# A change to a kernel

A Trainium2 kernel in Tile for eight cores. Each change is traced through the code before it is run; then its result is given, and at the end why.

## The inputs

From the reference program:

~~~python
D_MODEL = 1024
BATCH = 1
SEQ = 1024
DEPTH = 1
D_ATT = D_MODEL // 2
D_SSM = D_MODEL - D_ATT
HEAD_DIM = 64
ATT_HEADS = D_ATT // HEAD_DIM
ATT_KV_HEADS = 2
GQA = ATT_HEADS // ATT_KV_HEADS
KV_DIM = ATT_KV_HEADS * HEAD_DIM
L_CMP = 32
CMP_STRIDE = 16
L_SLC = 64
TOP_N = 8
WIN = 256
QBLK = 128
FORCE_SCORE = 1.0e4
NEG_INF = -1.0e30
SSM_HEAD_DIM = 64
SSM_HEADS = D_SSM // SSM_HEAD_DIM
SSM_GROUPS = 2
HEADS_PER_GROUP = SSM_HEADS // SSM_GROUPS
D_STATE = 128
CONV_W = 4
SSD_CHUNK = 128
D_CONV = D_SSM + 2 * SSM_GROUPS * D_STATE
N_EGROUPS = 4
EXPERTS_PER_GROUP = 4
N_EXPERTS = N_EGROUPS * EXPERTS_PER_GROUP
TOP_K_INNER = 2
D_EXPERT = 256
SPLIT_SIZES = (D_ATT, KV_DIM, KV_DIM, KV_DIM, KV_DIM, KV_DIM, KV_DIM, ATT_HEADS * 3, D_SSM, D_CONV, SSM_HEADS)
D_IN = sum(SPLIT_SIZES)
EPS = 1e-6
kernel_name = "nsa_ssd_hymba_hiermoe_trunk"
~~~

The reference program's inputs, by name, type and shape, before any split over the cores:

~~~text
x: bfloat16 [1, 1024, 1024]
attn_norm_w: bfloat16 [1, 1024]
w_in: bfloat16 [1, 1024, 2848]
q_norm_w: bfloat16 [1, 64]
k_norm_w: bfloat16 [1, 3, 64]
cmp_pe: bfloat16 [1, 2, 32, 64]
cmp_w1: bfloat16 [1, 2, 2048, 64]
cmp_w2: bfloat16 [1, 2, 64, 64]
attn_out_norm_w: bfloat16 [1, 512]
conv_w: bfloat16 [1, 4, 1024]
conv_b: bfloat16 [1, 1024]
dt_bias: bfloat16 [1, 8]
A_log: bfloat16 [1, 8]
D_skip: bfloat16 [1, 8]
ssm_norm_w: bfloat16 [1, 512]
w_out: bfloat16 [1, 1024, 1024]
ffn_norm_w: bfloat16 [1, 1024]
router_g_w: bfloat16 [1, 1024, 4]
router_g_b: bfloat16 [1, 4]
router_e_w: bfloat16 [1, 1024, 16]
router_e_b: bfloat16 [1, 16]
w_gate: bfloat16 [1, 16, 1024, 256]
w_up: bfloat16 [1, 16, 1024, 256]
w_down: bfloat16 [1, 16, 256, 1024]
~~~

## The kernel

This version passes the check below. Parts that the changes do not touch are left out, as marked.

~~~python
import numpy as np
from concourse import mybir
import concourse.bass as bass
F32 = mybir.dt.float32
BF = mybir.dt.bfloat16
H = mybir.dt.float16
AF = mybir.ActivationFunctionType
ALU = mybir.AluOpType
AX = mybir.AxisListType
GROUPS = [list(range(8))]
EPS = 1e-6
NEG = -60000.0
def input_shard_spec():
    ax = ("core_a", "core_b", "hbm")
    return {
        "w_gate": (None, ax, None, None),
        "w_up": (None, ax, None, None),
        "w_down": (None, ax, None, None),
    }
def _tables():
    slopes = np.exp2(-8.0 * (np.arange(8) + 1) / 8).astype(np.float32)
    p = np.arange(128)
# ... lines 23 to 62 left out
    st[:, 256:768] = np.tile(Mc.T, (1, 4))
    st[:, 768:896] = Wm
    st[:, 896:1408] = np.tile(Wm.T, (1, 4))
# ... lines 66 to 72 left out
def kernel(tc, ins, outs):
    nc = tc.nc
    V, S, G, T, SP = nc.vector, nc.scalar, nc.gpsimd, nc.tensor, nc.sync
# ... lines 76 to 80 left out
    with es:
        P0 = es.enter_context(tc.tile_pool(name="p0", bufs=1))
        pw = es.enter_context(tc.tile_pool(name="pw", bufs=2, space=bass.MemoryType.PSUM))
        pt = es.enter_context(tc.tile_pool(name="pt", bufs=1, space=bass.MemoryType.PSUM))
        pm = es.enter_context(tc.tile_pool(name="pm", bufs=1, space=bass.MemoryType.PSUM))
        px = es.enter_context(tc.tile_pool(name="px", bufs=2, space=bass.MemoryType.PSUM))
        po = es.enter_context(tc.tile_pool(name="po", bufs=2, space=bass.MemoryType.PSUM))
        es2 = es.enter_context(ExitStack())
        P1 = es2.enter_context(tc.tile_pool(name="p1", bufs=1))
        SC = es2.enter_context(tc.tile_pool(name="sc", bufs=2))
        es3 = ExitStack()
        PA = es3.enter_context(tc.tile_pool(name="pa", bufs=1, side="right"))
        cur = [P1]
        def sb(shape, dt, name, pool=None):
            return (pool or cur[0]).tile(shape, dt, name=name)
        def psw():
            return pw.tile([128, 512], F32, name="psw", tag="w")
        def pst():
            return pt.tile([128, 1024], H, name="pst", tag="t")
        def psm():
            return pm.tile([128, 512], F32, name="psm", tag="m")
        def psmt():
            return pm.tile([128, 1024], H, name="psmt", tag="m")
        def psx():
            return px.tile([128, 512], F32, name="psx", tag="x")
        def psxt():
            return px.tile([128, 1024], H, name="psxt", tag="x")
        def pso():
            return po.tile([128, 512], F32, name="pso", tag="o")
        def mm(out, l, r, start, stop, skip=False):
            return T.matmul(out, l, r, start=start, stop=stop, skip_group_check=skip)
# ... lines 112 to 123 left out
        W = sb([128, 8, 2848], BF, "W", PA)
# ... lines 125 to 140 left out
        QA = [sb([128, 4, 128], H, f"QA{g}") for g in range(2)]
        QAw = [sb([128, 4, 128], H, f"QAw{g}") for g in range(2)]
        mnd = [sb([128, 8, 105], H, f"mnd{i}") for i in range(2)]
# ... lines 144 to 172 left out
        KW = sb([128, 10, 514], H, "KW")
        G.memset(KW[:, 0:2, :], 0.0)
        ident = st[:, 0:128]
        Mc, McT, Wm, WmT = st[:, 128:256], st[:, 256:768], st[:, 768:896], st[:, 896:1408]
        tri, iota1 = stf[:, 0:128], stf[:, 264:392]
# ... lines 178 to 181 left out
        ones = sb([128, 128], F32, "ones", P0)
        V.memset(ones[:], 1.0)
        rs_n = [0]
        def rstd(ssq, n, rows, cols):
            rs_n[0] += 1
            t = sb([rows, cols], F32, f"rs{rs_n[0]}")
            V.tensor_scalar(t[:], ssq, 1.0 / n, EPS, ALU.mult, ALU.add)
            r = sb([rows, cols], F32, f"rr{rs_n[0]}")
            G.tensor_tensor(r[:], t[:], mhalf[0:rows, 0:cols], ALU.pow)
            return r
        def acc(ka, tile_ap):
            return (
                lambda g: ka[:, g, :],
                lambda g: tile_ap[:, g * 128:(g + 1) * 128],
                lambda g: tile_ap[:, 256 + g * 65:321 + g * 65],
                lambda g: tile_ap[:, 386 + g * 64:450 + g * 64],
            )
        mallw = sb([128, 8], F32, "mallw")
        malls = sb([128, 8], F32, "malls")
        m3 = sb([128, 8, 3], F32, "m3")
        def wm(h):
            g, hh = h // 4, h % 4
            ps = psx()
            mm(ps[:, 0:256], QAw[g][:, hh, :], KAw[:, 0:2, g, :], True, False, True)
            mm(ps[:, 256:384], QAw[g][:, hh, :], KAw[:, 2, g, :], False, False, True)
            mm(ps[:, 0:128], ident, Wm, False, False, True)
            mm(ps[:, 256:384], ident, Mc, False, True, True)
            V.tensor_reduce(mallw[:, h:h + 1], ps[:, 0:384], AX.X, ALU.max)
        def sel_units(g):
            def own():
                ps = psx()
                for hh in range(4):
                    mm(ps[:, hh * 128:(hh + 1) * 128], QA[g][:, hh, :], KAo[:, g, :], hh == 0, False, True)
                    mm(ps[:, hh * 128:(hh + 1) * 128], ident, Mc, False, hh == 3, True)
                V.tensor_reduce(m3[:, 4 * g:4 * g + 4, 2], ps[:].rearrange("p (h t) -> p h t", h=4), AX.X, ALU.max)
            def unit(hh, hf):
                ps = psx()
                mm(ps[:], QA[g][:, hh, :], KAs[:, 4 * hf:4 * hf + 4, g, :], True, True)
                V.tensor_reduce(m3[:, 4 * g + hh, hf:hf + 1], ps[:], AX.X, ALU.max)
            return [own] + [lambda hh=hh, hf=hf: unit(hh, hf) for hh in range(4) for hf in range(2)]
        def sel_max_done(g):
            V.tensor_reduce(malls[:, 4 * g:4 * g + 4], m3[:, 4 * g:4 * g + 4, :], AX.X, ALU.max)
        def put_max(Qa, mall, md, g):
            V.tensor_scalar(md[:, 4 * g:4 * g + 4, 96], mall[:, 4 * g:4 * g + 4], -1.0, None, ALU.mult)
            mf = md[:].rearrange("p h s -> p (h s)")
            ps = pst()
            for hh in range(4):
                h = 4 * g + hh
                T.transpose(ps[0:104, hh * 128:(hh + 1) * 128], mf[:, h * 104:h * 104 + 104], ident)
            S.copy(Qa[g][96:104], ps[96:104, 0:512].rearrange("p (h t) -> p h t", h=4))
        def steps(Qa, slots, mask_k, g):
            O = []
            pTs = {}
            def score(si):
                ka, kb = slots[si][0:2]
                p2 = psw()
                mk = mask_k.get(si)
                mm(p2[:], ka(g), Qa[g][:], True, False)
                mm(p2[:], kb(g), QB[:, 4 * g:4 * g + 4, :], False, mk is None)
                if mk is not None:
                    mm(p2[:], ident, mk, False, True)
                pTs[si] = SC.tile([128, 4, 128], H, name="pT", tag="pT", bufs=4)
                S.activation(pTs[si][:].rearrange("p h t -> p (h t)"), p2[:], AF.Exp)
            def value(si):
                if si == 0:
                    O.append(pso())
                vv, vl = slots[si][2:4]
                for hh in range(4):
                    mm(O[0][:, hh * 65:hh * 65 + 65], pTs[si][:, hh, :], vv(g), si == 0 and hh == 0, False, True)
                    mm(O[0][:, hh * 65:hh * 65 + 64], pTs[si][:, hh, :], vl(g), False, si == len(slots) - 1 and hh == 3, True)
            n = len(slots)
            out = [lambda: score(0)]
            for si in range(n):
                if si + 1 < n:
                    out.append(lambda si=si: score(si + 1))
                out.append(lambda si=si: value(si))
            def norm(nm, gi, first=False):
                cf = sb([128, 4], F32, f"cf{nm}{g}")
                ov = O[0][:, 0:260].rearrange("p (h e) -> p h e", e=65)
                V.reciprocal(cf[:], ov[:, :, 64])
                V.tensor_tensor(cf[:], cf[:], gt[:, 4 * g:4 * g + 4, gi], ALU.mult)
                tmp = SC.tile([128, 4, 64], F32, name="otmp", tag="otmp")
                if first:
                    return V.tensor_tensor(oat[:, 4 * g:4 * g + 4, :], ov[:, :, 0:64], cf[:].unsqueeze(2).to_broadcast([128, 4, 64]), ALU.mult)
                V.tensor_tensor(tmp[:], ov[:, :, 0:64], cf[:].unsqueeze(2).to_broadcast([128, 4, 64]), ALU.mult)
                V.tensor_add(oat[:, 4 * g:4 * g + 4, :], oat[:, 4 * g:4 * g + 4, :], tmp[:])
            return out, norm
        def merge(a, b):
            i = j = 0
            while i < len(a) or j < len(b):
                if j >= len(b) or (i < len(a) and i * len(b) <= j * len(a)):
                    a[i]()
                    i += 1
                else:
                    b[j]()
                    j += 1
        with tc.manual_schedule(engines={mybir.EngineType.PE, mybir.EngineType.DVE, mybir.EngineType.Activation, mybir.EngineType.Pool}):
# ... lines 279 to 283 left out
            uT = sb([128, 2, 8, 148], H, "uT", PA)
            def n1(xin, rows, nm):
                sq = SC.tile([128, 1024], BF, name="sq", tag="big")
                ss = sb([rows, 1], F32, "ss" + nm)
                S.activation(sq[0:rows, :], xin, AF.Square, accum_out=ss[:])
                u = SC.tile([128, 1024], F32, name="u32", tag="big2")
                V.tensor_tensor(u[0:rows, :], xin, nw[0:rows, :], ALU.mult)
                return u, rstd(ss[:], 1024, rows, 1)
            def n2h(u, r, rows):
                uh = SC.tile([128, 1024], H, name="uh", tag="uh")
                S.activation(uh[0:rows, :], u[0:rows, :], AF.Copy, scale=r[:, 0:1])
                return uh
            def n2l(u, r, rows, uh):
                ul = SC.tile([128, 1024], H, name="ul", tag="ul")
                V.scalar_tensor_tensor(ul[0:rows, :], u[0:rows, :], r[:, 0:1], uh[0:rows, :], ALU.mult, ALU.subtract)
                return ul
            def uT_own(i, t):
                ps = psxt()
                for k in range(8):
                    T.transpose(ps[:, k * 128:(k + 1) * 128], t[:, k * 128:(k + 1) * 128], ident)
                (V.tensor_copy if i == 0 else S.copy)(uT[:, i, :, 3:131], ps[:].rearrange("p (k t) -> p k t", k=8))
            def uT_halo(i, t):
                ps = psxt()
                for k in range(8):
                    T.transpose(ps[:, k * 20:k * 20 + 19], t[0:19, k * 128:(k + 1) * 128], ident[0:19, 0:19])
                pv = ps[:, 0:160].rearrange("p (k t) -> p k t", k=8)
                V.tensor_copy(uT[:, i, :, 0:3], pv[:, :, 0:3])
                V.tensor_copy(uT[:, i, :, 131:147], pv[:, :, 3:19])
# ... lines 312 to 329 left out
            sqk = SC.tile([128, 512], F32, name="sqk", tag="big")
# ... lines 331 to 333 left out
            kn = SC.tile([128, 4, 64], F32, name="kn", tag="kn")
            V.tensor_tensor(kn[:].rearrange("p (s g) d -> p s g d", s=2), kv4[:, :, 0:2, :], qkw[:, 128:256].rearrange("p (s d) -> p s d", s=2).unsqueeze(2).to_broadcast([128, 2, 2, 64]), ALU.mult)
            rk = rstd(ss[:, 8:12], 64, 128, 4)
            pp = px.tile([128, 1024], BF, name="ppe", tag="x")
# ... lines 338 to 350 left out
            def kcbuild(kv):
                for g in range(2):
                    for hf in range(2):
                        src = kc32[kv][:, g, 16 * hf:16 * hf + 128].rearrange("p (n l) -> p l n", l=16)
                        dh = kcb[kv][:, 16 * hf:16 * hf + 16, 8 * g:8 * g + 8]
                        (S.copy if kv else V.tensor_copy)(dh, src)
                        V.tensor_sub(kcb[kv][:, 16 * hf:16 * hf + 16, 16 + 8 * g:24 + 8 * g], src, dh)
# ... lines 358 to 360 left out
            def qmm(i):
                for k in range(8):
                    mm(psq[:], uT[:, i, k, 3:131], W[:, k, 0:512], k == 0 and i == 0, k == 7 and i == 1)
            qmm(0)
            knw = SC.tile([128, 4, 64], F32, name="knw", tag="kn")
# ... lines 366 to 371 left out
            for kv in range(2):
                ps2 = psx()
                for l in range(32):
                    mm(ps2[0:64, 0:33], w1[:, kv, l, :], kcb[kv][:, l, :], l == 0, l == 31)
                hps.append(ps2)
            qmm(1)
            def hfin(kv):
# ... lines 379 to 381 left out
                hx = sb([64, 16], F32, f"hx{kv}")
                V.scalar_tensor_tensor(hx[:], hp[:, 0:16], hp[:, 32:33], hp[:, 16:32], ALU.add, ALU.add)
                th = sb([64, 16], F32, f"th{kv}")
                S.activation(th[:], hx[:], AF.Tanh, scale=0.5)
                V.scalar_tensor_tensor(th[:], th[:], 1.0, hx[:], ALU.add, ALU.mult)
                h2 = sb([64, 2, 16], H, f"h2{kv}")
                V.tensor_scalar(h2[:, 0, :], th[:], 0.5, None, ALU.mult)
# ... lines 389 to 395 left out
            for j in range(4):
                T.transpose(psT[:, j * 128:(j + 1) * 128], ksrc[:, j].rearrange("p a d -> p (a d)"), ident)
            for s, pay in ((1, payw), (0, pays)):
                V.tensor_copy(pay[:, 0:256], psT[:, s * 256:(s + 1) * 256])
# ... lines 400 to 403 left out
            KS = sb([128, 8, 514], H, "KS")
            def ag_k(dst, pay, stm):
                with tc.collective(replica_groups=GROUPS, shared_outs=[dst], sems=1, stream=stm) as cc:
                    inc = cc.remote_dma_broadcast_einops(dst, pay[:], remote_sem=cc.sems[0], repeat="R p f -> S p R f")
                    cc.wait_inc(cc.sems[0], inc, acquire=[dst])
            ag_k(KW[:, 2:10, :], payw, "kw")
            KL = sb([128, 2, 514], H, "KL")
            SP.dma_start(out=KL[:], in_=KW[:, bass.ds(pid, 2), :])
            psc = psx()
            for kv in range(2):
                for g in range(2):
                    for i in range(2):
                        lo = kv * 128 + g * 64
                        mm(psc[0:8, lo:lo + 64], hid[kv][:, i, 8 * g:8 * g + 8], w2[:, kv, :], lo == 0 and i == 0, lo == 192 and i == 1, True)
            ck = sb([8, 256], F32, "ck")
            S.copy(ck[:], psc[0:8, 0:256])
            csq = sb([8, 128], F32, "csq")
            V.tensor_mul(csq[:], ck[:, 0:128], ck[:, 0:128])
            css = sb([8, 2], F32, "css")
            V.tensor_reduce(css[:], csq[:].rearrange("p (g d) -> p g d", g=2), AX.X, ALU.add)
            cr = rstd(css[:], 64, 8, 2)
            psg = psm()
            for k in range(8):
                for i in range(2):
                    mm(psg[:, 0:24], uT[:, i, k, 3:131], W[:, k, 1280:1304], k == 0 and i == 0, False, True)
                    mm(psg[:, 24:32], uT[:, i, k, 3:131], W[:, k, 2840:2848], False, k == 7 and i == 1, True)
            sqq = SC.tile([128, 512], F32, name="sqq", tag="big")
            S.activation(sqq[:, 0:512], psq[:], AF.Square)
            V.tensor_reduce(ss[:, 0:8], sqq[:, 0:512].rearrange("p (h d) -> p h d", h=8), AX.X, ALU.add)
            qw8 = sb([128, 64], F32, "qw8")
            V.tensor_scalar(qw8[:], qkw[:, 0:64], 0.125, None, ALU.mult)
            rq = rstd(ss[:, 0:8], 64, 128, 8)
            qn = SC.tile([128, 8, 64], F32, name="qn", tag="qn")
            V.tensor_tensor(qn[:], psq[:].rearrange("p (h d) -> p h d", h=8), qw8[:].unsqueeze(1).to_broadcast([128, 8, 64]), ALU.mult)
            gt = sb([128, 8, 3], F32, "gt")
            S.activation(gt[:], psg[:, 0:24].rearrange("p (h c) -> p h c", h=8), AF.Tanh, scale=0.5)
            V.tensor_scalar(gt[:], gt[:], 0.5, 0.5, ALU.mult, ALU.add)
            dtr = sb([128, 8], F32, "dtr")
            V.tensor_tensor(dtr[:], psg[:, 24:32], sv[:, 0:8], ALU.add)
            xa = sb([128, 8, 128], F32, "xa")
            xc = sb([128, 8, 131], F32, "xc")
            def xbc(grp):
                ps = psw()
                first, last = True, grp[-1]
                for a, ii in enumerate(grp):
                    for k in range(8):
                        for i in range(2):
                            mm(ps[:, a * 131:(a + 1) * 131], W[:, k, 1816 + 128 * ii:1944 + 128 * ii], uT[:, i, k, 0:131], first, ii == last and k == 7 and i == 1, True)
                            first = False
                S.copy(xc[:, grp[0]:last + 1, :], ps[:, 0:131 * len(grp)].rearrange("p (a t) -> p a t", t=131))
            def conv_v(grp):
                V.tensor_scalar(xc[:, grp[0]:grp[-1] + 1, 0:3], xc[:, grp[0]:grp[-1] + 1, 0:3], tab[:, 56:57], None, ALU.mult)
                for ii in grp:
                    S.activation(xa[:, ii, :], xc[:, ii, 0:128], AF.Identity, bias=cw[:, 4, ii:ii + 1], scale=cw[:, 0, ii:ii + 1])
                for j in range(1, 4):
                    for ii in grp:
                        V.scalar_tensor_tensor(xa[:, ii, :], xc[:, ii, j:j + 128], cw[:, j, ii:ii + 1], xa[:, ii, :], ALU.mult, ALU.add)
            def conv_g(lo):
                V.tensor_scalar(xc[:, lo:lo + 2, 0:3], xc[:, lo:lo + 2, 0:3], tab[:, 56:57], None, ALU.mult)
                ctmp = SC.tile([128, 2, 128], F32, name="ctmp", tag="ctmp", bufs=1)
                for j in range(4):
                    wj = cw[:, j, lo:lo + 2].unsqueeze(2).to_broadcast([128, 2, 128])
                    G.tensor_tensor((ctmp if j else xa[:, lo:lo + 2])[:], xc[:, lo:lo + 2, j:j + 128], wj, ALU.mult)
                    G.tensor_tensor(xa[:, lo:lo + 2], xa[:, lo:lo + 2], cw[:, 4, lo:lo + 2].unsqueeze(2).to_broadcast([128, 2, 128]) if j == 0 else ctmp[:], ALU.add)
            xbc((0, 1, 2))
            ckn = sb([8, 2, 64], F32, "ckn")
# ... lines 470 to 479 left out
            for i in range(6):
                T.transpose(ps[:, i * 8:i * 8 + 8], csrc[:, i].rearrange("p g d -> p (g d)"), ident[0:8, 0:8])
            pc = sb([128, 48], H, "pc")
            V.tensor_copy(pc[:], ps[:, 0:48])
# ... lines 484 to 487 left out
            qnw = SC.tile([128, 8, 64], F32, name="qnw", tag="qn")
# ... lines 489 to 492 left out
            pp = pm.tile([128, 1024], BF, name="pcw", tag="m")
            T.transpose(pp[:, 0:40], cw_r[:], identb[0:40, 0:40])
            cw = sb([128, 5, 8], F32, "cw")
            V.tensor_scalar(cw[:], pp[:, 0:40].rearrange("p (j i) -> p j i", j=5), 0.5, None, ALU.mult)
            dt = sb([128, 8], F32, "dt")
            S.activation(dt[:], dtr[:], AF.Softplus)
            An = sb([128, 8], F32, "An")
            S.activation(An[:], sv[:, 8:16], AF.Exp)
            G.tensor_copy(KAo[0:64], pays[0:64, 0:256].rearrange("p (g t) -> p g t", g=2))
            G.tensor_copy(KAw[0:64, 2], payw[0:64, 0:256].rearrange("p (g t) -> p g t", g=2))
# ... lines 503 to 515 left out
            xbc((3, 4, 5))
            conv_v((0, 1, 2))
            conv_g(4)
            QB = sb([128, 8, 128], H, "QB")
            ps = pst()
            for h in range(8):
                T.transpose(ps[:, h * 128:(h + 1) * 128], qsrc[:, h].rearrange("p a d -> p (a d)"), ident)
            pv = ps[:].rearrange("p (h t) -> p h t", h=8)
            S.copy(QB[:], pv)
            for hf in range(2):
                G.tensor_copy(KAs[0:64, 4 * hf:4 * hf + 4], KS[0:64, 4 * hf:4 * hf + 4, 0:256].rearrange("p s (g t) -> p s g t", g=2))
            for g in range(2):
                V.tensor_copy(QAw[g][0:64], QB[64:128, 4 * g:4 * g + 4])
            kcv = kcg[:].rearrange("p r (a n) -> p r a n", a=6)
            psS = psx()
            for h in range(8):
                g = h // 4
                mm(psS[:, h * 64:(h + 1) * 64], QB[:, h, :], kcv[:, :, g, :], h == 0, False, True)
                mm(psS[:, h * 64:(h + 1) * 64], QB[:, h, :], kcv[:, :, 2 + g, :], False, False, True)
            mm(psS[:], ident, tabh[:], False, True, True)
            wslots = [acc(KAw[:, 0], KL[:, 0, :]), acc(KAw[:, 1], KL[:, 1, :]), acc(KAw[:, 2], payw[:])]
            sslots = [acc(KAs[:, r], KS[:, r, :]) for r in range(8)] + [acc(KAo, pays)]
            w0, wn0 = steps(QAw, wslots, {0: WmT, 2: McT}, 0)
            w1_, wn1 = steps(QAw, wslots, {0: WmT, 2: McT}, 1)
            sc3 = psS[:].rearrange("p (h n) -> p h n", h=8)
            mc = sb([128, 8], F32, "mc")
            V.tensor_reduce(mc[:], sc3, AX.X, ALU.max)
            V.tensor_scalar(mc[:], mc[:], -30000.0, None, ALU.max)
            sc2 = SC.tile([128, 8, 64], F32, name="sc2", tag="sc")
            V.tensor_tensor(sc2[:], sc3, mc[:].unsqueeze(2).to_broadcast([128, 8, 64]), ALU.subtract)
            ec = SC.tile([128, 8, 64], F32, name="ec", tag="ec")
            S.activation(ec[:], sc2[:], AF.Exp)
            xbc((6, 7))
            for g in range(2):
                S.copy(QA[g][0:64], QB[64:128, 4 * g:4 * g + 4])
            conv_g(6)
            pdm = pso()
            def dummy(n):
                for i in range(n):
                    mm(pdm[:], wrm[:, 0:128], wrm[:], True, True)
            dummy(4)
            wm(0)
            dummy(4)
            sm = sb([128, 8], F32, "sm")
            V.tensor_reduce(sm[:], ec[:], AX.X, ALU.add)
            V.tensor_scalar(sm[:], sm[:], 1e-30, None, ALU.max)
            V.reciprocal(sm[:], sm[:])
            pcm = SC.tile([128, 8, 64], F32, name="pcm", tag="ec")
            V.tensor_tensor(pcm[:], ec[:], sm[:].unsqueeze(2).to_broadcast([128, 8, 64]), ALU.mult)
            wm(1)
            dummy(6)
            pch = sb([128, 8, 64], H, "pch")
            S.copy(pch[:], pcm[:])
            imp = sb([128, 2, 64], F32, "imp")
            V.tensor_reduce(imp[:], pcm[:].rearrange("p (g h) n -> p g n h", g=2), AX.X, ALU.add)
            i4 = imp[:].rearrange("p g (j a) -> p g j a", a=4)
            sco = sb([128, 2, 16], F32, "sco")
            V.tensor_reduce(sco[:], i4, AX.X, ALU.add)
            V.scalar_tensor_tensor(sco[:], i4[:, :, :, 3], -0.5, sco[:], ALU.mult, ALU.add)
            V.scalar_tensor_tensor(sco[:, :, 1:16], i4[:, :, 0:15, 3], 0.5, sco[:, :, 1:16], ALU.mult, ALU.add)
            V.tensor_tensor(sco[:], sco[:], tab[:, 0:16].unsqueeze(1).to_broadcast([128, 2, 16]), ALU.mult)
            V.tensor_tensor(sco[:], sco[:], tab[:, 16:32].unsqueeze(1).to_broadcast([128, 2, 16]), ALU.add)
            mx8 = sb([128, 2, 8], F32, "mx8")
            bsrc = sb([128, 2, 80], H, "bsrc")
            V.memset(bsrc[:], 0.0)
            slm = sb([128, 2, 16], F32, "slm")
            for g in range(2):
                V.max(mx8[:, g, :], sco[:, g, :])
                V.scalar_tensor_tensor(slm[:, g, :], sco[:, g, :], mx8[:, g, 7:8], tab[:, 32:48], ALU.is_ge, ALU.mult)
            V.tensor_scalar(bsrc[:, :, 64:80], slm[:], -NEG, NEG, ALU.mult, ALU.add)
            conv_v((3,))
            a = sb([128, 8], F32, "a")
            V.scalar_tensor_tensor(a[:], dt[:], -1.0, An[:], ALU.mult, ALU.mult)
            psa = psm()
            mm(psa[:, 0:8], tri, a[:], True, False, True)
            mm(psa[:, 8:16], ones[:], a[:], False, True, True)
            acs = sb([128, 16], F32, "acs")
            V.tensor_copy(acs[:], psa[:, 0:16])
            nacs = sb([128, 8], F32, "nacs")
            V.tensor_scalar(nacs[:], acs[:, 0:8], -1.0, None, ALU.mult)
            dec = sb([128, 8], F32, "dec")
            V.tensor_sub(dec[:], acs[:, 8:16], acs[:, 0:8])
            S.activation(dec[:], dec[:], AF.Exp)
            ein = sb([128, 8], F32, "ein")
            S.activation(ein[:], acs[:, 0:8], AF.Exp)
            zs = sb([128, 512], F32, "zs")
            psz = psm()
            def zmm(k):
                for i in range(2):
                    mm(psz[:], uT[:, i, k, 3:131], W[:, k, 1304:1816], k == 0 and i == 0, k == 7 and i == 1)
            def z_fin():
                S.activation(zs[:], psz[:], AF.Tanh, scale=0.5)
                V.scalar_tensor_tensor(zs[:], zs[:], 1.0, psz[:], ALU.add, ALU.mult)
            wm(2)
            for k in range(4):
                zmm(k)
            wm(3)
            for k in range(4, 8):
                zmm(k)
            psb = pst()
            for g in range(2):
                T.transpose(psb[0:80, g * 128:(g + 1) * 128], bsrc[:, g, :], ident)
            for g in range(2):
                V.tensor_copy(QA[g][64:80], psb[64:80, g * 128:(g + 1) * 128].unsqueeze(1).to_broadcast([16, 4, 128]))
            put_max(QAw, mallw, mnd[0], 0)
            xb = sb([128, 8, 128], H, "xb")
            xbl = sb([128, 4, 128], H, "xbl")
            def x_act():
                xth = SC.tile([128, 1024], F32, name="xth", tag="big2")
                xaf = xa[:].rearrange("p i t -> p (i t)")
                S.activation(xth[:], xaf, AF.Tanh)
                xl = SC.tile([128, 1024], F32, name="xl", tag="big2")
                V.scalar_tensor_tensor(xl[:], xth[:], 1.0, xaf, ALU.add, ALU.mult)
                S.copy(xb[:].rearrange("p i t -> p (i t)"), xl[:])
                G.tensor_sub(xbl[:].rearrange("p i t -> p (i t)"), xl[:, 0:512], xb[:, 0:4].rearrange("p i t -> p (i t)"))
            oat = sb([128, 8, 64], F32, "oat")
            vcs = sb([128, 2, 8, 8], H, "vcs")
            vcm = sb([64, 2, 128], H, "vcm")
            pcT = sb([64, 8, 128], H, "pcT")
            def vc_t():
                ps = pst()
                for i in range(2):
                    V.tensor_copy(vcs[:, i], kcv[:, :, 4 + i, :])
                    T.transpose(ps[0:64, i * 128:(i + 1) * 128], vcs[:, i].rearrange("p r n -> p (r n)"), ident)
                V.tensor_copy(vcm[:], ps[0:64, 0:256].rearrange("p (i d) -> p i d", i=2))
            def pc_t():
                ps = pst()
                for h in range(8):
                    T.transpose(ps[0:64, h * 128:(h + 1) * 128], pch[:, h, :], ident)
                S.copy(pcT[:], ps[0:64].rearrange("p (h t) -> p h t", h=8))
            u0, u1 = sel_units(0), sel_units(1)
            es3.close()
            PL = es.enter_context(tc.tile_pool(name="pl", bufs=1, side="right", reuse_waits="tile"))
            wo = sb([128, 8, 1024], BF, "wo", PL)
            SP.dma_start(out=wo[:], in_=ins["w_out"][0].rearrange("(k p) n -> p k n", p=128))
            Lm = sb([128, 8, 128], H, "Lm", PL)
            GT = sb([128, 2, 128], F32, "GT", PL)
            psy_ = []
            def d_cb():
                pcb = psm()
                for g in range(2):
                    mm(pcb[:, g * 128:(g + 1) * 128], xb[:, 4 + g, :], xb[:, 6 + g, :], g == 0, g == 1, True)
                S.copy(GT[:].rearrange("p g t -> p (g t)"), pcb[:, 0:256])
            def d_seg(g):
                ps = psm()
                for hh in range(4):
                    h = 4 * g + hh
                    mm(ps[:, hh * 128:(hh + 1) * 128], a[:, h:h + 1].to_broadcast([128, 128]), tri, hh == 0, False, True)
                mm(ps[:], ident, McT, False, True, True)
                sg = SC.tile([128, 4, 128], F32, name="sg", tag="uh")
                for hh in range(4):
                    S.activation(sg[:, hh, :], ps[:, hh * 128:(hh + 1) * 128], AF.Exp, bias=nacs[:, 4 * g + hh:4 * g + hh + 1])
                V.tensor_tensor(Lm[:, 4 * g:4 * g + 4, :], sg[:], GT[:, g, :].unsqueeze(1).to_broadcast([128, 4, 128]), ALU.mult)
            def d_y():
                psy = psm()
                psy_.append(psy)
                for h in range(8):
                    mm(psy[:, h * 64:(h + 1) * 64], Lm[:, h, :], Xh[:, h, :], h == 0, h == 7, True)
# ... lines 674 to 678 left out
            Xd = sb([128, 8, 64], H, "Xd", PL)
            stp = sb([128, 8, 33], mybir.dt.int32, "stp", PL)
            stg = sb([128, 8, 33], mybir.dt.int32, "stg", PL)
            ys = sb([128, 8, 64], F32, "ys", PL)
            sing = sb([128, 8, 64], H, "sing", PL)
            def xs_hi():
                ps = psmt()
                for ii in range(6):
                    T.transpose(ps[:, ii * 128:(ii + 1) * 128], xb[:, ii, :], ident)
                V.tensor_copy(xsB[:], ps[:, 512:768].rearrange("p (i t) -> p i t", i=2))
                S.copy(xs32[:].rearrange("p h d -> p (h d)"), ps[:, 0:512])
            def xs_lo():
                ps = psmt()
                for ii in range(4):
                    T.transpose(ps[:, ii * 128:(ii + 1) * 128], xbl[:, ii, :], ident)
                V.tensor_tensor(xs32[:].rearrange("p h d -> p (h d)"), xs32[:].rearrange("p h d -> p (h d)"), ps[:, 0:512], ALU.add)
            def x_dt():
                G.tensor_tensor(Xf[:], xs, dt[:].unsqueeze(2).to_broadcast([128, 8, 64]), ALU.mult)
                S.copy(Xh[:], Xf[:])
                G.tensor_tensor(Xd[:], Xf[:], dec[:].unsqueeze(2).to_broadcast([128, 8, 64]), ALU.mult)
                G.tensor_tensor(ys[:], xs, sv[:, 16:24].unsqueeze(2).to_broadcast([128, 8, 64]), ALU.mult)
            def ocmp():
                psO = pso()
                for h in range(8):
                    g = h // 4
                    for i in range(2):
                        mm(psO[:, h * 64:(h + 1) * 64], pcT[:, h, :], vcm[:, i, g * 64:(g + 1) * 64], h == 0 and i == 0, h == 7 and i == 1, True)
                tmp = SC.tile([128, 8, 64], F32, name="ocm", tag="qn")
                V.tensor_tensor(tmp[:], psO[:].rearrange("p (h d) -> p h d", h=8), gt[:, :, 0:1].to_broadcast([128, 8, 64]), ALU.mult)
                V.tensor_add(oat[:], oat[:], tmp[:])
            def states():
                pss = psm()
                for g in range(2):
                    mm(pss[:, g * 256:(g + 1) * 256], xsB[:, g, :], Xd[:, 4 * g:4 * g + 4, :], g == 0, g == 1, True)
                S.copy(stp[:, :, 0:32].bitcast(H), pss[:].rearrange("p (h d) -> p h d", h=8))
                V.tensor_copy(stp[:, :, 32:33].bitcast(F32), acs[:, 8:16].unsqueeze(2))
                with tc.collective(replica_groups=GROUPS, shared_outs=[stg[:]], sems=1, stream="c3") as cc:
                    inc = cc.remote_dma_broadcast_einops(stg[:], stp[:], remote_sem=cc.sems[0], rearrange="R p S f -> S p R f")
                    cc.wait_inc(cc.sems[0], inc, acquire=[stg[:]])
            def scan():
                eat = sb([128, 8], F32, "eat")
                S.activation(eat[:].unsqueeze(2), stg[:, :, 32:33].bitcast(F32), AF.Exp)
                sin = sb([128, 8, 64], F32, "sin", PL)
                V.memset(sin[:, 0, :], 0.0)
                for r in range(7):
                    V.scalar_tensor_tensor(sin[:, r + 1, :], sin[:, r, :], eat[:, r:r + 1], stg[:, r, 0:32].bitcast(H), ALU.mult, ALU.add)
                sinh = sb([128, 8, 64], H, "sinh", PL)
                V.tensor_copy(sinh[:], sin[:])
                with tc.collective(replica_groups=GROUPS, shared_outs=[sing[:]], sems=1, stream="c4") as cc:
                    inc = cc.remote_dma_broadcast_einops(sing[:], sinh[:], remote_sem=cc.sems[0], rearrange="R p S f -> S p R f")
                    cc.wait_inc(cc.sems[0], inc, acquire=[sing[:]])
            def y_off():
                psf = psm()
                for g in range(2):
                    mm(psf[:, g * 256:(g + 1) * 256], xb[:, 6 + g, :], sing[:, 4 * g:4 * g + 4, :], g == 0, g == 1, True)
                V.tensor_tensor(yo[:], psf[:].rearrange("p (h d) -> p h d", h=8), ein[:].unsqueeze(2).to_broadcast([128, 8, 64]), ALU.mult)
                V.tensor_add(yo[:], yo[:], ys[:])
                V.scalar_tensor_tensor(yz[:], yo[:].rearrange("p h d -> p (h d)"), 0.5, zs[:], ALU.mult, ALU.mult)
            def y_add():
                V.tensor_tensor(ys[:], ys[:], psy_[0][:].rearrange("p (h d) -> p h d", h=8), ALU.add)
            yo = sb([128, 8, 64], F32, "yo", PL)
            yz = sb([128, 512], F32, "yz", PL)
# ... lines 741 to 745 left out
            def norm_y():
                so = sb([128, 2], F32, "so_y")
                sq = SC.tile([128, 512], F32, name="sqo", tag="big")
                for g in range(2):
                    S.activation(sq[:, g * 256:(g + 1) * 256], yz[:, g * 256:(g + 1) * 256], AF.Square, accum_out=so[:, g:g + 1])
                m32 = SC.tile([128, 512], F32, name="m32", tag="ul")
                V.tensor_tensor(m32[:], yz[:], onw[:, 512:1024], ALU.mult)
                r = rstd(so[:], 256, 128, 2)
                for g in range(2):
                    sl = slice(g * 256, (g + 1) * 256)
                    ml = slice(512 + g * 256, 768 + g * 256)
                    S.activation(mix[:, 0, ml], m32[:, sl], AF.Copy, scale=r[:, g:g + 1])
                    V.scalar_tensor_tensor(mix[:, 1, ml], m32[:, sl], r[:, g:g + 1], mix[:, 0, ml], ALU.mult, ALU.subtract)
            def mixT(hf, i):
                ps = pst()
                for k in range(4):
                    kk = hf * 4 + k
                    T.transpose(ps[:, k * 128:(k + 1) * 128], mix[:, i, kk * 128:(kk + 1) * 128], ident)
                V.tensor_copy(mT[:, i, hf * 4:hf * 4 + 4, :], ps[:, 0:512].rearrange("p (k t) -> p k t", k=4))
            def half_a(g):
                sl = slice(g * 256, (g + 1) * 256)
                src = oat[:, 4 * g:4 * g + 4, :].rearrange("p h d -> p (h d)")
                S.activation(sq_a[:, sl], src, AF.Square, accum_out=so_a[:, g:g + 1])
                V.tensor_tensor(m32_a[:, sl], src, onw[:, sl], ALU.mult)
            wg = sb([128, 2, 8, 256], BF, "wg", PL)
            wu = sb([128, 2, 8, 256], BF, "wu", PL)
            wd = sb([128, 2, 2, 1024], BF, "wd", PL)
            def w_load(e, after):
                for w in (wg[0:1, e, 0, 0:2], wu[0:1, e, 0, 0:2], wd[0:1, e, 0, 0:2]):
                    G.tensor_copy(w, after)
                SP.dma_start(out=wg[:, e], in_=ins["w_gate"][0, e].rearrange("(k p) f -> p k f", p=128))
                SP.dma_start(out=wu[:, e], in_=ins["w_up"][0, e].rearrange("(k p) f -> p k f", p=128))
                SP.dma_start(out=wd[:, e], in_=ins["w_down"][0, e].rearrange("(k p) f -> p k f", p=128))
            dmx = []
            def pdummy(n):
                ps = psx()
                for i in range(n):
                    mm(ps[:], ident, McT, i == 0, i == n - 1)
            merge(u0[0:5], [lambda: wm(4), lambda: wm(5)] + w0[0:4] + [lambda: wm(6), lambda: wm(7)])
            x_act()
            merge(u0[5:], w0[4:])
            sel_max_done(0)
            put_max(QA, malls, mnd[1], 0)
            put_max(QAw, mallw, mnd[0], 1)
            wn0("w", 2, True)
            z_fin()
            pdummy(5)
            s0, sn0 = steps(QA, sslots, {8: McT}, 0)
            s1, sn1 = steps(QA, sslots, {8: McT}, 1)
            fill = u1[0:2] + [xs_hi] + u1[2:4] + w1_[0:2] + [xs_lo] + u1[4:6] + w1_[2:4] + [x_dt, vc_t] + u1[6:9] + w1_[4:] + [pc_t, lambda: wn1("w", 2, True), d_cb, states]
            merge(s0, fill)
            sel_max_done(1)
            put_max(QA, malls, mnd[1], 1)
            sn0("s", 1)
            pdummy(5)
            fill = [ocmp, lambda: d_seg(0), scan, lambda: w_load(0, stg[0:1, 0, 0:1].bitcast(H)), lambda: w_load(1, sing[0:1, 0, 0:2]), lambda: d_seg(1), lambda: half_a(0), d_y, y_add, lambda: None, y_off, norm_y, lambda: mixT(1, 0), lambda: mixT(1, 1)]
            merge(s1, fill)
            po_ = [psx(), psx()]
            def oproj(ks, iis, first, last):
                for nh in range(2):
                    for i in iis:
                        for k in ks:
                            mm(po_[nh][:], mT[:, i, k, :], wo[:, k, nh * 512:(nh + 1) * 512], first and i == iis[0] and k == ks[0], last and i == iis[-1] and k == ks[-1])
            sn1("s", 1)
            oproj((4, 5, 6, 7), (0, 1), True, False)
            half_a(1)
            V.tensor_add(so_a[:, 0:1], so_a[:, 0:1], so_a[:, 1:2])
            r = rstd(so_a[:, 0:1], 512, 128, 1)
            S.activation(mix[:, 0, 0:512], m32_a[:], AF.Copy, scale=r[:, 0:1])
            mixT(0, 0)
            V.scalar_tensor_tensor(mix[:, 1, 0:512], m32_a[:], r[:, 0:1], mix[:, 0, 0:512], ALU.mult, ALU.subtract)
            oproj((0, 1, 2, 3), (0,), False, False)
            mixT(0, 1)
            hres = sb([128, 1024], F32, "hres", P0)
            for nh in range(2):
                for k in range(4):
                    mm(po_[nh][:], mT[:, 1, k, :], wo[:, k, nh * 512:(nh + 1) * 512], False, k == 3)
                V.tensor_tensor(hres[:, nh * 512:(nh + 1) * 512], po_[nh][:], xt[:, nh * 512:(nh + 1) * 512], ALU.add)
        es2.close()
        PB = es.enter_context(tc.tile_pool(name="pb", bufs=1, reuse_waits="tile"))
        SB = es.enter_context(tc.tile_pool(name="sb2", bufs=2, reuse_waits="tile"))
        cur[0] = PB
        s2 = sb([128, 3], F32, "s2")
        hw = sb([128, 1024], F32, "hw")
        for nh in range(2):
            cs = slice(nh * 512, nh * 512 + 512)
            sq = sb([128, 512], BF, f"sq2{nh}")
            S.activation(sq[:], hres[:, cs], AF.Square, accum_out=s2[:, nh:nh + 1])
            V.tensor_tensor(hw[:, cs], hres[:, cs], fw[:, cs], ALU.mult)
        V.tensor_add(s2[:, 2:3], s2[:, 0:1], s2[:, 1:2])
        r2 = rstd(s2[:, 2:3], 1024, 128, 1)
# ... lines 837 to 839 left out
        ps = pst()
        for nh in range(2):
            cs = slice(nh * 512, nh * 512 + 512)
            S.activation(u2h[:, cs], hw[:, cs], AF.Copy, scale=r2[:, 0:1])
            for k in range(4 * nh, 4 * nh + 4):
                T.transpose(ps[:, k * 128:(k + 1) * 128], u2h[:, k * 128:(k + 1) * 128], ident)
        pv = ps[:].rearrange("p (k t) -> p k t", k=8)
        V.tensor_copy(u2T[0][:, 0:4], pv[:, 0:4])
# ... lines 848 to 851 left out
        ps = psmt()
        for k in range(8):
            T.transpose(ps[:, k * 128:(k + 1) * 128], u2l[:, k * 128:(k + 1) * 128], ident)
        V.tensor_copy(u2T[1][:], ps[:].rearrange("p (k t) -> p k t", k=8))
        ps = psw()
        for i in range(2):
            for k in range(8):
                mm(ps[:, 0:20], u2T[i][:, k, :], wr[:, k, :], i == 0 and k == 0, i == 1 and k == 7)
        lg = sb([128, 20], F32, "lg")
        V.tensor_tensor(lg[:], ps[:, 0:20], sv[:, 24:44], ALU.add)
        gm = sb([128, 1], F32, "gm")
        V.tensor_reduce(gm[:], lg[:, 0:4], AX.X, ALU.max)
        gmk = sb([128, 4], F32, "gmk")
        V.tensor_scalar(gmk[:], lg[:, 0:4], gm[:], None, ALU.is_ge)
        pcs = psm()
        mm(pcs[:, 0:4], tri, gmk[:], True, False, True)
        mm(pcs[:, 4:8], ones[:], gmk[:], False, True, True)
        s4 = sb([128, 4], F32, "s4")
        V.tensor_tensor(s4[:], pcs[:, 0:4], gmk[:], ALU.mult)
        oh = sb([128, 4, 128], H, "oh")
        V.tensor_tensor(oh[:], iota1.unsqueeze(1).to_broadcast([128, 4, 128]), s4[:].unsqueeze(2).to_broadcast([128, 4, 128]), ALU.is_equal)
        def dispatch(sl, nm):
            pay = PB.tile([128, 2, 8, 4, 64], H, name="pay" + nm, tag="pay")
            xg = sb([128, 2, 8, 4, 64], H, "xg" + nm)
            for hf in range(2):
                for kk in range(2):
                    ps = psx() if kk else psw()
                    for j in range(2):
                        k = 4 * hf + 2 * kk + j
# ... lines 881 to 895 left out
        gsum = sb([128, 1], F32, "gsum")
        S.activation(ge[:], lg[:, 0:4], AF.Exp, bias=ngm[:], accum_out=gsum[:])
        gb = sb([128, 4], F32, "gb")
        V.tensor_scalar(gb[:], gmk[:], 1e30, -1e30, ALU.mult, ALU.add)
        el = sb([128, 16], F32, "el")
        V.tensor_tensor(el[:].rearrange("p (g e) -> p g e", g=4), lg[:, 4:20].rearrange("p (g e) -> p g e", g=4), gb[:].unsqueeze(2).to_broadcast([128, 4, 4]), ALU.add)
        e8 = sb([128, 8], F32, "e8")
        V.max(e8[:], el[:])
        nt1 = sb([128, 1], F32, "nt1")
        V.tensor_scalar(nt1[:], e8[:, 0:1], -1.0, None, ALU.mult)
        ee = sb([128, 17], F32, "ee")
        S.activation(ee[:, 0:16], el[:], AF.Exp, bias=nt1[:])
        S.activation(ee[:, 16:17], e8[:, 1:2], AF.Exp, bias=nt1[:])
        den = sb([128, 1], F32, "den")
        V.scalar_tensor_tensor(den[:], ee[:, 16:17], 1.0, gsum[:], ALU.add, ALU.mult)
        V.reciprocal(den[:], den[:])
        cmb = sb([128, 16], F32, "cmb")
# ... lines 913 to 917 left out
        def weights(sl, nm):
            pay = PB.tile([128, 8, 130], H, name="payc" + nm, tag="payc")
            cg = PB.tile([128, 8, 130], H, name="cg" + nm, tag="cg")
# ... lines 921 to 932 left out
        PT = sb([64, 2, 4, 128], H, "PT")
        def unperm(i):
            ps = pst()
            for g in range(4):
                T.transpose(ps[0:64, g * 128:(g + 1) * 128], oh[:, g, 64 * i:64 * i + 64], ident)
            V.tensor_copy(PT[:, i], ps[0:64, 0:512].rearrange("p (g t) -> p g t", g=4))
        hTA = sb([128, 2, 2, 8, 64], BF, "hTA")
        hTB = sb([128, 2, 2, 8, 64], BF, "hTB")
        NQ = 4
        CW = 1024 // NQ
        def gate_up(hT, xg, cg):
            for e in range(2):
                for f in range(2):
                    pg = psw()
                    for k in range(8):
                        mm(pg[:], wg[:, e, k, f * 128:(f + 1) * 128], xg[:, k // 4, :, k % 4, :], k == 0, k == 7)
                    pu = psx()
                    for k in range(8):
                        mm(pu[:], wu[:, e, k, f * 128:(f + 1) * 128], xg[:, k // 4, :, k % 4, :], k == 0, k == 7)
                    sg_ = SB.tile([128, 512], BF, name="sgl", tag="sgl")
                    S.activation(sg_[:], pg[:], AF.Silu)
                    sc_ = SB.tile([128, 512], BF, name="sgc", tag="sgc")
                    V.tensor_mul(sc_[:].rearrange("p (r t) -> p r t", r=8), sg_[:].rearrange("p (r t) -> p r t", r=8), cg[:, :, e * 64:(e + 1) * 64])
                    V.tensor_mul(hT[:, e, f], sc_[:].rearrange("p (r t) -> p r t", r=8), pu[:].rearrange("p (r t) -> p r t", r=8))
        def down(hT, cs, w, dst):
            for b in range(4):
                ps = psx() if b % 2 else psw()
                for j in range(4):
                    mm(ps[:, 0:w], hT[:, j // 2, j % 2, 2 * b:2 * b + 2, :], wd[:, j // 2, j % 2, cs], j == 0, j == 3)
                V.tensor_copy(dst[:, 2 * b, :], ps[0:64, 0:w])
                S.copy(dst[:, 2 * b + 1, :], ps[64:128, 0:w])
# ... lines 964 to 966 left out
        V.tensor_reduce(flf[:], cgA[0:1, :, 128], AX.X, ALU.max)
        flag = sb([1, 1], mybir.dt.int32, "flag")
        V.tensor_scalar(flag[:], flf[:], 64.5, None, ALU.is_gt)
        E_ = mybir.EngineType
        more = nc.values_load(flag[0:1, 0:1], engines=[E_.PE, E_.DVE, E_.Activation, E_.Pool])
        with tc.If(more > 0):
# ... lines 973 to 976 left out
            for q in range(2):
                cs = slice(q * 512, (q + 1) * 512)
                ypB = PB.tile([64, 8, 512], BF, name=f"ypB{q}", tag="ypB")
                down(hTB, cs, 512, ypB[:])
                yrB = PB.tile([64, 8, 512], BF, name=f"yrB{q}", tag="yrB")
# ... lines 982 to 985 left out
                for r in range(8):
                    mm(ps[:], PT[:, 1, r // 2, :], yrB[:, r, :], r == 0, r == 7)
                V.tensor_tensor(hres[:, cs], hres[:, cs], ps[:], ALU.add)
        yrs = {}
        def send(q):
            cs = slice(q * CW, (q + 1) * CW)
            yp = PB.tile([64, 8, CW], BF, name=f"yp{q}", tag="yp", bufs=4)
            down(hTA, cs, CW, yp[:])
            yrs[q] = PB.tile([64, 8, CW], BF, name=f"yr{q}", tag="yr", bufs=4)
            with tc.collective(replica_groups=GROUPS, shared_outs=[yrs[q][:]], sems=1, stream=f"y{q}") as cc:
                inc = cc.remote_dma_broadcast_einops(yrs[q][:], yp[:], remote_sem=cc.sems[0], rearrange="R p S n -> S p R n")
                cc.wait_inc(cc.sems[0], inc, acquire=[yrs[q][:]])
        def finish(q):
            cs = slice(q * CW, (q + 1) * CW)
            ps = pso()
            for r in range(8):
                mm(ps[:, 0:CW], PT[:, 0, r // 2, :], yrs[q][:, r, :], r == 0, r == 7)
            oq = sb([128, CW], BF, f"oq{q}", PB)
            V.tensor_tensor(oq[:], hres[:, cs], ps[:, 0:CW], ALU.add)
            og = PB.tile([128, 8, CW], BF, name=f"og{q}", tag="og", bufs=3)
            with tc.collective(replica_groups=GROUPS, shared_outs=[og[:]], sems=1, stream=f"o{q}") as cc:
                inc = cc.remote_dma_broadcast_einops(og[:], oq[:], remote_sem=cc.sems[0], repeat="R p n -> S p R n")
                cc.wait_inc(cc.sems[0], inc, acquire=[og[:]])
            SP.dma_start(out=outs[0][0].rearrange("(r p) n -> p r n", p=128)[:, :, cs], in_=og[:])
# ... lines 1010 to 1017 left out
~~~

## The check

Each version is built for the chip and then run in the instruction-level simulator with its race detector on. The run must end, and the outputs must be finite and agree with the reference within bounds. A version can fail by a data race, a semaphore race, a deadlock, NaN or inf, wrong values, a read of memory that it has not written, or a refusal by the build. The simulator fills memory that was never written with NaN and refuses most reads of bytes that still belong to an earlier tile. Tile gives a tile its slot at its first write; tiles of one tag take their slots in the order in which the code first writes them, while other ready work may be reordered; a deadlock over slots is found when the kernel is built.

## Change 1, to the kernel above

~~~diff
--- before.py
+++ after.py
@@ -563,7 +563,16 @@
             pcm = SC.tile([128, 8, 64], F32, name="pcm", tag="ec")
             V.tensor_tensor(pcm[:], ec[:], sm[:].unsqueeze(2).to_broadcast([128, 8, 64]), ALU.mult)
             wm(1)
-            dummy(6)
+            zs = sb([128, 512], F32, "zs")
+            psz = psm()
+            def zmm(k):
+                for i in range(2):
+                    mm(psz[:], uT[:, i, k, 3:131], W[:, k, 1304:1816], k == 0 and i == 0, k == 7 and i == 1)
+            def z_fin():
+                S.activation(zs[:], psz[:], AF.Tanh, scale=0.5)
+                V.scalar_tensor_tensor(zs[:], zs[:], 1.0, psz[:], ALU.add, ALU.mult)
+            for k in range(8):
+                zmm(k)
             pch = sb([128, 8, 64], H, "pch")
             S.copy(pch[:], pcm[:])
             imp = sb([128, 2, 64], F32, "imp")
@@ -583,47 +592,21 @@
                 V.max(mx8[:, g, :], sco[:, g, :])
                 V.scalar_tensor_tensor(slm[:, g, :], sco[:, g, :], mx8[:, g, 7:8], tab[:, 32:48], ALU.is_ge, ALU.mult)
             V.tensor_scalar(bsrc[:, :, 64:80], slm[:], -NEG, NEG, ALU.mult, ALU.add)
-            conv_v((3,))
-            a = sb([128, 8], F32, "a")
-            V.scalar_tensor_tensor(a[:], dt[:], -1.0, An[:], ALU.mult, ALU.mult)
-            psa = psm()
-            mm(psa[:, 0:8], tri, a[:], True, False, True)
-            mm(psa[:, 8:16], ones[:], a[:], False, True, True)
-            acs = sb([128, 16], F32, "acs")
-            V.tensor_copy(acs[:], psa[:, 0:16])
-            nacs = sb([128, 8], F32, "nacs")
-            V.tensor_scalar(nacs[:], acs[:, 0:8], -1.0, None, ALU.mult)
-            dec = sb([128, 8], F32, "dec")
-            V.tensor_sub(dec[:], acs[:, 8:16], acs[:, 0:8])
-            S.activation(dec[:], dec[:], AF.Exp)
-            ein = sb([128, 8], F32, "ein")
-            S.activation(ein[:], acs[:, 0:8], AF.Exp)
-            zs = sb([128, 512], F32, "zs")
-            psz = psm()
-            def zmm(k):
-                for i in range(2):
-                    mm(psz[:], uT[:, i, k, 3:131], W[:, k, 1304:1816], k == 0 and i == 0, k == 7 and i == 1)
-            def z_fin():
-                S.activation(zs[:], psz[:], AF.Tanh, scale=0.5)
-                V.scalar_tensor_tensor(zs[:], zs[:], 1.0, psz[:], ALU.add, ALU.mult)
-            wm(2)
-            for k in range(4):
-                zmm(k)
-            wm(3)
-            for k in range(4, 8):
-                zmm(k)
             psb = pst()
             for g in range(2):
                 T.transpose(psb[0:80, g * 128:(g + 1) * 128], bsrc[:, g, :], ident)
             for g in range(2):
                 V.tensor_copy(QA[g][64:80], psb[64:80, g * 128:(g + 1) * 128].unsqueeze(1).to_broadcast([16, 4, 128]))
-            put_max(QAw, mallw, mnd[0], 0)
+            conv_v((3,))
+            wm(2)
+            wm(3)
             xb = sb([128, 8, 128], H, "xb")
             xbl = sb([128, 4, 128], H, "xbl")
-            def x_act():
-                xth = SC.tile([128, 1024], F32, name="xth", tag="big2")
-                xaf = xa[:].rearrange("p i t -> p (i t)")
+            xth = SC.tile([128, 1024], F32, name="xth", tag="big2")
+            xaf = xa[:].rearrange("p i t -> p (i t)")
+            def x1():
                 S.activation(xth[:], xaf, AF.Tanh)
+            def x2():
                 xl = SC.tile([128, 1024], F32, name="xl", tag="big2")
                 V.scalar_tensor_tensor(xl[:], xth[:], 1.0, xaf, ALU.add, ALU.mult)
                 S.copy(xb[:].rearrange("p i t -> p (i t)"), xl[:])
@@ -776,30 +759,51 @@
                 SP.dma_start(out=wg[:, e], in_=ins["w_gate"][0, e].rearrange("(k p) f -> p k f", p=128))
                 SP.dma_start(out=wu[:, e], in_=ins["w_up"][0, e].rearrange("(k p) f -> p k f", p=128))
                 SP.dma_start(out=wd[:, e], in_=ins["w_down"][0, e].rearrange("(k p) f -> p k f", p=128))
-            dmx = []
-            def pdummy(n):
-                ps = psx()
-                for i in range(n):
-                    mm(ps[:], ident, McT, i == 0, i == n - 1)
-            merge(u0[0:5], [lambda: wm(4), lambda: wm(5)] + w0[0:4] + [lambda: wm(6), lambda: wm(7)])
-            x_act()
-            merge(u0[5:], w0[4:])
+            for f in u0[0:2]:
+                f()
+            put_max(QAw, mallw, mnd[0], 0)
+            wm(4)
+            u0[2]()
+            x1()
+            wm(5)
+            u0[3]()
+            x2()
+            wm(6)
+            wm(7)
+            merge(u0[4:], w0)
+            a = sb([128, 8], F32, "a")
+            V.scalar_tensor_tensor(a[:], dt[:], -1.0, An[:], ALU.mult, ALU.mult)
+            psa = psm()
+            mm(psa[:, 0:8], tri, a[:], True, False, True)
+            mm(psa[:, 8:16], ones[:], a[:], False, True, True)
+            acs = sb([128, 16], F32, "acs")
+            V.tensor_copy(acs[:], psa[:, 0:16])
+            nacs = sb([128, 8], F32, "nacs")
+            V.tensor_scalar(nacs[:], acs[:, 0:8], -1.0, None, ALU.mult)
+            dec = sb([128, 8], F32, "dec")
+            V.tensor_sub(dec[:], acs[:, 8:16], acs[:, 0:8])
+            S.activation(dec[:], dec[:], AF.Exp)
+            ein = sb([128, 8], F32, "ein")
+            S.activation(ein[:], acs[:, 0:8], AF.Exp)
             sel_max_done(0)
             put_max(QA, malls, mnd[1], 0)
             put_max(QAw, mallw, mnd[0], 1)
+            xs_hi()
+            xs_lo()
+            x_dt()
             wn0("w", 2, True)
             z_fin()
-            pdummy(5)
             s0, sn0 = steps(QA, sslots, {8: McT}, 0)
             s1, sn1 = steps(QA, sslots, {8: McT}, 1)
-            fill = u1[0:2] + [xs_hi] + u1[2:4] + w1_[0:2] + [xs_lo] + u1[4:6] + w1_[2:4] + [x_dt, vc_t] + u1[6:9] + w1_[4:] + [pc_t, lambda: wn1("w", 2, True), d_cb, states]
+            fill = u1[0:3] + w1_[0:3] + u1[3:5] + [vc_t] + w1_[3:] + u1[5:7] + [states, pc_t, lambda: wn1("w", 2, True)] + u1[7:] + [d_cb]
             merge(s0, fill)
             sel_max_done(1)
             put_max(QA, malls, mnd[1], 1)
             sn0("s", 1)
-            pdummy(5)
-            fill = [ocmp, lambda: d_seg(0), scan, lambda: w_load(0, stg[0:1, 0, 0:1].bitcast(H)), lambda: w_load(1, sing[0:1, 0, 0:2]), lambda: d_seg(1), lambda: half_a(0), d_y, y_add, lambda: None, y_off, norm_y, lambda: mixT(1, 0), lambda: mixT(1, 1)]
+            fill = [lambda: d_seg(0), scan, ocmp, lambda: d_seg(1), lambda: half_a(0), d_y, y_add, y_off, norm_y, lambda: w_load(0, stg[0:1, 0, 0:1].bitcast(H)), lambda: w_load(1, sing[0:1, 0, 0:2])]
             merge(s1, fill)
+            mixT(1, 0)
+            mixT(1, 1)
             po_ = [psx(), psx()]
             def oproj(ks, iis, first, last):
                 for nh in range(2):
~~~

### Trace

1. Hunks in order.
 - Hunk 1: `dummy(6)` is removed. `zs`, `psz = psm()`, `zmm` and `z_fin` are defined here, and all eight `zmm(k)` run after `wm(1)`. This touches PSUM pool `pm`, tag "m", plus `uT` and `W`.
 - Hunk 2: the block `a`, `psa`, `acs`, `nacs`, `dec`, `ein` leaves this place. `psb` and the `QA[g][64:80]` copies come before `conv_v((3,))`, `wm(2)`, `wm(3)`. `put_max(QAw, mallw, mnd[0], 0)` leaves. `x_act` becomes `x1` and `x2`, with `xth` named outside (tag "big2").
 - Hunk 3: `pdummy` goes. The `u0`/`w0` interleaving changes. The `psa` block sits after `merge(u0[4:], w0)`. `xs_hi()`, `xs_lo()`, `x_dt()` run before `wn0` and `z_fin()`. The two fill lists are reordered, and the `mixT(1, …)` calls follow the second merge.

2. `zmm` at its new place. It reads `uT[:, i, k, 3:131]` and `W[:, k, 1304:1816]`. Are both still allocated? They are in pool `PA`, closed by `es3.close()`, which comes later, after `u0, u1 = sel_units(0), sel_units(1)`. `xbc((6, 7))`, the last other reader, is also earlier. At k=0, i=0 start is true; middle trips k=3 have both flags false; at k=7, i=1 stop is true. The output is 512 fp32, which is one 2 KiB bank. The matmul group is well formed, and the reads come before the close.

3. Tag "m" slots. `pm = es.enter_context(tc.tile_pool(name="pm", bufs=1, space=bass.MemoryType.PSUM))`, and `psm`, `psmt` and `pcw` share `tag="m"`, so one slot serves them all. Which "m" tiles are first written in order after `pcw`? In the old order: `psa`, then `psz`, then (after `z_fin()`) those of the first fill. In the new order: `psz` (hunk 1), then `psa` (hunk 3), then the `psmt` of `xs_hi`, then that of `xs_lo`, with `z_fin()` after all of these.

4. The suspicion: does `psz` have all of its accesses behind it when `psa` needs the slot? Accessors of `psz` are the 16 matmuls of `zmm` and, in `z_fin`, `S.activation(zs[:], psz[:], AF.Tanh, scale=0.5)` and `V.scalar_tensor_tensor(zs[:], zs[:], 1.0, psz[:], ALU.add, ALU.mult)`. The slot is released only after the last accessor, the DVE one. The call `z_fin()` is printed after `wn0("w", 2, True)`, hence after the `psa` block. So `mm(psa[:, 0:8], tri, a[:], True, False, True)` must wait for two instructions that stand later in the code.

5. Can those later instructions run ahead? The whole section is under `tc.manual_schedule(engines={… PE, … DVE, … Activation, … Pool})`. Every engine concerned is named there, so the written order is taken as its queue order.
 - PE queue: `zmm(0..7)`, …, `w0` scores and values, then `mm(psa…)`.
 - DVE queue: …, `V.tensor_copy(acs[:], psa[:, 0:16])`, `nacs`, `dec`, …, `wn0`, then `z_fin`'s `scalar_tensor_tensor`.
 - ACT queue: …, `S.activation(dec[:], dec[:], AF.Exp)`, `ein`, …, then `z_fin`'s Tanh.

6. The cycle with these queues. PE's `psa` matmul waits for the release of `psz`. That release waits for DVE's `z_fin` instruction. DVE reaches it only after `tensor_copy(acs, psa)`, which waits for the `psa` matmul. A second loop runs through ACT: `dec`'s Exp needs DVE's `tensor_sub` from `acs`, and Tanh stands behind it. The Trainium skill states that the ScalarE, VectorE and GpSimdE queues are strict FIFO and that TensorE's matmuls stay in program order, and `manual_schedule` fixes the written order on all four engines, so none of these instructions overtakes another on its engine. There is only one slot, so no second bank breaks the loop.

7. Does the same fault occur again? `xs_hi` takes `psmt()` (tag "m") before `z_fin()`, and its transposes would wait for the same release if `psa` were gone. `V.tensor_copy(xsB…)` also precedes `z_fin` on DVE. Without `psa` in tag "m", the loop would still close there. In the old code `z_fin()` stood before `merge(s0, fill)`, which contained `xs_hi`, and `psa` was read before `psz`'s first write, so the slot passed cleanly.

8. Remaining places: `put_max(QAw, mallw, mnd[0], 0)` reads `mallw[:, 0:4]`, written by `wm(0)` to `wm(3)`, all earlier. It still precedes `w0`. `u0[0]` and `u0[1]` read `QA[0]` after the `psb` copies. Partitions 96–103 are initialised, if at all, in left-out lines, unchanged.

9. `x1` reads `xa` in all eight slices: groups 0–2, 3, 4–5 and 6–7 come from `conv_v((0,1,2))`, `conv_v((3,))`, `conv_g(4)`, `conv_g(6)`, all before. `xth` gets its "big2" slot at the Tanh, before `xl`, with two slots in `SC`. `x2` precedes `xs_hi`, which reads `xb`, and `xs_lo`, which reads `xbl`.

10. `dec` is written in the moved block before `x_dt` uses it. `acs[:, 8:16]` and `Xd` precede `states`. `ein` precedes `y_off`, and `nacs` precedes `d_seg`. `GT` from `d_cb`, last in the first fill, precedes `d_seg(0)`.

11. The list splits: `u0` has 9 entries, taken as 0:2, 2, 3, 4:. `u1` is split 0:3, 3:5, 5:7, 7:. `w1_` has 6 entries, split 0:3 and 3:. None is lost or repeated. `ocmp` reads `pcT`, `vcm` from `pc_t`, `vc_t` in the first fill, and adds to `oat` after `wn0` and `wn1` have set both halves. For tag "o", `pdm` and `w0`'s tile are finished before `s0`'s and `w1_`'s tiles need their slots. These hold.

12. Weighing. The single-slot cycle of steps 4 to 6 is met on every schedule that keeps the written engine order, and it involves no data values. No competing fault appeared in steps 8 to 11. The forecast is a deadlock over the "m" slot, `psa` waiting for `psz`, expected when the kernel is built.

Verdict before the run: it deadlocks (chance of passing: 3 in 100).

### Result

The version deadlocked.

~~~text
concourse.bass_interp.DeadlockException: Deadlock detected!
Tile psm_1101 (needed by I-1102, InstMatmult from kernel.py::111) is waiting for a slot of tag 'm' of pool 'pm' (bufs=1); all of that tag's slots are held by psm_895.
If the tiles on a line above must be live at the same time, raise bufs= for their tag or give some of them another tag.
Core 0, ins I-1103, InstMatmult from kernel.py::111 deadlocked waiting for instruction I-1102, InstMatmult from kernel.py::111 to start in instruction I-1103
Core 0, ins I-1105, InstTensorCopy from kernel.py::780 deadlocked waiting for instruction I-1102, InstMatmult from kernel.py::111 to complete in instruction I-1105
Core 0, ins I-1105, InstTensorCopy from kernel.py::780 deadlocked waiting for instruction I-1103, InstMatmult from kernel.py::111 to complete in instruction I-1105
Core 0, ins I-1107, InstTensorScalarPtr from kernel.py::782 deadlocked waiting for instruction I-1105, InstTensorCopy from kernel.py::780 to complete in instruction I-1107
Core 0, ins I-1109, InstTensorTensor from kernel.py::784 deadlocked waiting for instruction I-1105, InstTensorCopy from kernel.py::780 to complete in instruction I-1109
Core 0, ins I-1109, InstTensorTensor from kernel.py::784 deadlocked waiting for instruction I-1107, InstTensorScalarPtr from kernel.py::782 to start in instruction I-1109
Core 0, ins I-1110, InstActivation from kernel.py::785 deadlocked waiting for instruction I-1109, InstTensorTensor from kernel.py::784 to complete in instruction I-1110
Core 0, ins I-1112, InstActivation from kernel.py::787 deadlocked waiting for instruction I-1105, InstTensorCopy from kernel.py::780 to complete in instruction I-1112
Core 0, ins I-1112, InstActivation from kernel.py::787 deadlocked waiting for instruction I-1110, InstActivation from kernel.py::785 to start in instruction I-1112
Core 0, ins I-1113, InstTensorReduce from kernel.py:
~~~

## Trying a fix

Steps 4 to 6 found it: psm_895 is `psz`, psm_1101 is `psa`, and I-1102 is its first matmul, through line 111. Lines 780 to 787 queue behind it; the message is cut afterwards. `z_fin()` must precede `psa`, which also cures step 7's `xs_hi`.

~~~diff
--- before.py
+++ after.py
@@ -772,4 +772,5 @@
             wm(7)
             merge(u0[4:], w0)
+            z_fin()
             a = sb([128, 8], F32, "a")
             V.scalar_tensor_tensor(a[:], dt[:], -1.0, An[:], ALU.mult, ALU.mult)
@@ -793,5 +794,4 @@
             x_dt()
             wn0("w", 2, True)
-            z_fin()
             s0, sn0 = steps(QA, sslots, {8: McT}, 0)
             s1, sn1 = steps(QA, sslots, {8: McT}, 1)
~~~

Both readers of `psz` now stand before `psa` on the Activation and DVE queues, and need only finished matmuls and `zs`. The tag then passes from `psz` to `psa` and the two `psmt` tiles, each read before the next. No tile is added, and outside `z_fin` `zs` is first read in `y_off`. The remaining risk is a fault that the deadlock hid in the reordered fills; the printed lines show at most four live `pT` tiles and two of tag "o", so passing is likely. Chance of passing: 90 in 100.

The patched version passed the check.

The pass confirms that with `z_fin()` ahead of the `psa` block the "m" slot is handed on and that the reordered fills hide no second fault from the check; the patched version was not run on a chip. The patch cures the fault and keeps the rest of the change. It gives up only the late place of `z_fin()`, behind `wn0`. Any place between the last `zmm(k)` and the first write of `psa` would satisfy the slot. The try's "`z_fin()` must precede `psa`" asks for more than breaking the loop needs: it is enough that, on the DVE and Activation queues, both readers of `psz` stand ahead of the first instruction that waits on `psa`.

## Why change 1 failed

The deciding rule is that a one-slot tag passes to a new tile only after every access to the old one. It comes from Tile's slot allocation with `bufs=1` in pool `pm`; here `manual_schedule` keeps the last of those accesses behind the new tile's readers.

In the kernel before change 1, `psa` was copied to `acs` before `psz` was first written, and `z_fin()` preceded `xs_hi`.

On a chip. The build stops while the instructions are being ordered, so no program exists and nothing reaches a chip.

The trace in hindsight. The forecast was right by the real cause; steps 3 to 6 decided it, from the single "m" slot to the DVE and Activation order.

Step 5's "the written order is taken as its queue order" was an assumption about the builder. The message supports it: it lists instructions that wait for an earlier one on the same engine only to start.

Step 7's second closing of the loop, at `xs_hi`, was never reached by a run; moving `z_fin()` ahead of `psa` also puts it ahead of `xs_hi()`, so the patched version does not have it. Steps 8 to 11 found no other fault, and the patched version keeps those lines, so its pass agrees with them. Step 8 left the contents of partitions 96–103 of `QA` to left-out lines.

To carry over. When a change reorders first writes of tiles that share a `bufs=1` tag under `manual_schedule`, list for each tile its last accesses and check that none of them depends on, or stands on its engine's queue behind, the next tile's first write or anything that waits on that write. Writing them all before the next tile's first write is the simple way to be sure.
